# Construction of the distance-bias tables for the prompt's selected-block and window attention

A Trainium2 kernel in raw Bass, reviewed for correctness before it was run.

## The reference

~~~python
import jax
import jax.numpy as jnp
from jax import lax
import numpy as np
D_MODEL = 1024
BATCH = 1
SEQ = 1024
DEPTH = 1
DEC_BATCH = 8
DEC_SEQ = 4
PAST_LEN = 512
PAGE_SIZE = 128
NSA_HEADS = 8
NSA_KV_HEADS = 2
NSA_GROUP = NSA_HEADS // NSA_KV_HEADS
NSA_HEAD_DIM = 64
NSA_WIDTH = NSA_HEADS * NSA_HEAD_DIM
NSA_KV_WIDTH = NSA_KV_HEADS * NSA_HEAD_DIM
CMP_BLOCK = 32
CMP_STRIDE = 16
CMP_HIDDEN = 2 * NSA_HEAD_DIM
SEL_BLOCK = 64
SEL_TOPN = 16
WINDOW = 512
GLA_HEADS = 4
GLA_KEY_WIDTH = D_MODEL // 2
GLA_VAL_WIDTH = D_MODEL
GLA_DK = GLA_KEY_WIDTH // GLA_HEADS
GLA_DV = GLA_VAL_WIDTH // GLA_HEADS
GLA_GATE_RANK = 16
GLA_GATE_TAU = 16.0
GLA_CHUNK = 32
Q_BLOCK = 128
NORM_EPS = 1e-6
NEG_INF = -1e30
TINY = 1e-30
FORCE_BONUS = 1e4
IN_SIZES = (NSA_WIDTH, 6 * NSA_KV_WIDTH, 3 * NSA_HEADS, NSA_WIDTH, GLA_KEY_WIDTH, GLA_KEY_WIDTH, GLA_VAL_WIDTH, GLA_GATE_RANK, GLA_VAL_WIDTH, 2 * D_MODEL)
D_IN = NSA_WIDTH * 2 + 6 * NSA_KV_WIDTH + 3 * NSA_HEADS + 2 * GLA_KEY_WIDTH + 2 * GLA_VAL_WIDTH + GLA_GATE_RANK + 2 * D_MODEL
kernel_name = 'hybrid_nsa_gla_gated_merge_step'
F32 = jnp.float32
def _split_offsets():
    return tuple(int(o) for o in np.cumsum(np.array(IN_SIZES))[:-1])
def rms_norm(x, g):
    xf = x.astype(F32)
    xf = xf * lax.rsqrt(jnp.mean(xf * xf, axis=-1, keepdims=True) + NORM_EPS)
    return xf.astype(x.dtype) * g
def alibi_slopes():
    h = jnp.arange(1, NSA_HEADS + 1, dtype=F32)
    return jnp.exp2(-8.0 * h / NSA_HEADS).reshape(NSA_KV_HEADS, NSA_GROUP)
def alibi_bias(slopes, dist):
    return -slopes[:, :, None, None] * dist[..., None, None, :, :].astype(F32)
def masked_softmax(s, mask):
    s = jnp.where(mask, s, NEG_INF)
    p = jnp.where(mask, jnp.exp(s - jnp.max(s, axis=-1, keepdims=True)), 0.0)
    return p / jnp.maximum(jnp.sum(p, axis=-1, keepdims=True), TINY)
def attend(q, k, v, bias, mask):
    scale = q.shape[-1] ** -0.5
    s = jnp.einsum('...qgrd,...kgd->...grqk', q.astype(F32), k.astype(F32)) * scale + bias
    p = masked_softmax(s, mask)
    o = jnp.einsum('...grqk,...kgd->...qgrd', p, v.astype(F32))
    return o, p
def compress_blocks(x, pe, w1, w2):
    B, L, G, hd = x.shape
    n_cmp = (L - CMP_BLOCK) // CMP_STRIDE + 1
    idx = np.arange(n_cmp)[:, None] * CMP_STRIDE + np.arange(CMP_BLOCK)[None, :]
    blocks = x[:, idx] + pe[:, None, :]
    flat = blocks.transpose(0, 1, 3, 2, 4).reshape(B, n_cmp, G, CMP_BLOCK * hd)
    return jax.nn.silu(flat @ w1) @ w2
def cmp_block_end(L):
    n_cmp = (L - CMP_BLOCK) // CMP_STRIDE + 1
    return np.arange(n_cmp) * CMP_STRIDE + CMP_BLOCK - 1
def sel_overlap(n_cmp, n_sel):
    cs = np.arange(n_cmp)[:, None] * CMP_STRIDE
    ss = np.arange(n_sel)[None, :] * SEL_BLOCK
    ov = np.clip(np.minimum(cs + CMP_BLOCK, ss + SEL_BLOCK) - np.maximum(cs, ss), 0, None)
    return jnp.asarray((ov / CMP_BLOCK).astype(np.float32))
def to_sel_blocks(x):
    B, L, G, hd = x.shape
    n_sel = -(-L // SEL_BLOCK)
    xp = jnp.pad(x, ((0, 0), (0, n_sel * SEL_BLOCK - L), (0, 0), (0, 0)))
    return xp.reshape(B, n_sel, SEL_BLOCK, G, hd)
def nsa_cmp_slc(q, q_pos, kc, vc, cmp_end, ks_blocks, vs_blocks, slopes):
    B, Tq, G, R, hd = q.shape
    dist_c = q_pos[:, None] - cmp_end[None, :]
    o_cmp, p_cmp = attend(q, kc, vc, alibi_bias(slopes, dist_c), (dist_c >= 0)[None, None])
    n_sel = ks_blocks.shape[1]
    imp = jnp.einsum('bgrqc,cs->bgqs', p_cmp, sel_overlap(kc.shape[1], n_sel))
    blk = np.arange(n_sel)
    valid = blk[None, :] * SEL_BLOCK <= q_pos[:, None]
    forced = (blk[None, :] == 0) | (blk[None, :] == q_pos[:, None] // SEL_BLOCK)
    score = jnp.where(valid, imp + jnp.where(forced, FORCE_BONUS, 0.0), NEG_INF)
    _, idx = lax.top_k(score, min(SEL_TOPN, n_sel))
    n = idx.shape[-1]
    bi = jnp.arange(B)[:, None, None, None]
    gi = jnp.arange(G)[None, :, None, None]
    kg = ks_blocks.transpose(0, 3, 1, 2, 4)[bi, gi, idx].reshape(B, G, Tq, n * SEL_BLOCK, hd)
    vg = vs_blocks.transpose(0, 3, 1, 2, 4)[bi, gi, idx].reshape(B, G, Tq, n * SEL_BLOCK, hd)
    kpos = (idx[..., None] * SEL_BLOCK + jnp.arange(SEL_BLOCK)).reshape(B, G, Tq, n * SEL_BLOCK)
    dist_s = q_pos[None, None, :, None] - kpos
    s = (jnp.einsum('bqgrd,bgqkd->bgrqk', q.astype(F32), kg.astype(F32)) * hd ** -0.5
         - slopes[None, :, :, None, None] * dist_s[:, :, None].astype(F32))
    p = masked_softmax(s, (dist_s >= 0)[:, :, None])
    o_slc = jnp.einsum('bgrqk,bgqkd->bqgrd', p, vg.astype(F32))
    return o_cmp, o_slc
def window_attend(q, k, v, q_pos, k_pos, slopes):
    dist = q_pos[..., :, None] - k_pos[..., None, :]
    mask = (dist >= 0) & (dist < WINDOW) & (k_pos[..., None, :] >= 0)
    o, _ = attend(q, k, v, alibi_bias(slopes, dist), mask[..., None, None, :, :])
    return o
def window_prompt(q, k, v, slopes):
    B, T = k.shape[:2]
    nqb = T // Q_BLOCK
    band = np.arange(nqb)[:, None] * Q_BLOCK + np.arange(WINDOW + Q_BLOCK)[None, :]
    pad = ((0, 0), (WINDOW, 0), (0, 0), (0, 0))
    kb = jnp.pad(k, pad)[:, band]
    vb = jnp.pad(v, pad)[:, band]
    qb = q.reshape(B, nqb, Q_BLOCK, NSA_KV_HEADS, NSA_GROUP, NSA_HEAD_DIM)
    o = window_attend(qb, kb, vb, np.arange(T).reshape(nqb, Q_BLOCK), band - WINDOW, slopes)
    return o.reshape(B, T, NSA_KV_HEADS, NSA_GROUP, NSA_HEAD_DIM)
def gla_chunked(q, k, v, log_a, s0, chunk):
    B, T, H, dk = q.shape
    dv = v.shape[-1]
    n = T // chunk
    def to_chunks(a):
        return a.astype(F32).reshape(B, n, chunk, H, a.shape[-1]).transpose(1, 0, 2, 3, 4)
    qc, kc, vc, gc = to_chunks(q), to_chunks(k), to_chunks(v), to_chunks(log_a)
    b = jnp.cumsum(gc, axis=2)
    b_last = b[:, :, -1:]
    q_dec = qc * jnp.exp(b)
    k_inv = kc * jnp.exp(-b)
    k_tail = kc * jnp.exp(b_last - b)
    causal = np.tril(np.ones((chunk, chunk), dtype=bool))
    a_intra = jnp.where(causal, jnp.einsum('nbihd,nbjhd->nbhij', q_dec, k_inv), 0.0)
    o_intra = jnp.einsum('nbhij,nbjhv->nbihv', a_intra, vc)
    def step(S, xs):
        qd, kt, vv, bl = xs
        o_inter = jnp.einsum('bihd,bhdv->bihv', qd, S)
        S = jnp.exp(bl[:, 0])[..., None] * S + jnp.einsum('bjhd,bjhv->bhdv', kt, vv)
        return S, o_inter
    s_final, o_inter = lax.scan(step, s0.astype(F32), (q_dec, k_tail, vc, b_last))
    o = (o_intra + o_inter).transpose(1, 0, 2, 3, 4).reshape(B, T, H, dv)
    return o, s_final
def mixer_inputs(h, w_in, a_up, a_b):
    B, T, _ = h.shape
    (q, kv, gate, z_a, q_g, k_g, v_g, a_low, z_b, merge) = jnp.split(h @ w_in, _split_offsets(), axis=-1)
    q = q.reshape(B, T, NSA_KV_HEADS, NSA_GROUP, NSA_HEAD_DIM)
    kv = kv.reshape(B, T, 6, NSA_KV_HEADS, NSA_HEAD_DIM)
    gate = jax.nn.sigmoid(gate.astype(F32)).reshape(B, T, 3, NSA_KV_HEADS, NSA_GROUP)
    q_g = q_g.reshape(B, T, GLA_HEADS, GLA_DK) * GLA_DK ** -0.5
    k_g = k_g.reshape(B, T, GLA_HEADS, GLA_DK)
    v_g = v_g.reshape(B, T, GLA_HEADS, GLA_DV)
    log_a = (jax.nn.log_sigmoid((a_low @ a_up + a_b).astype(F32)) / GLA_GATE_TAU).reshape(B, T, GLA_HEADS, GLA_DK)
    return (q, kv[:, :, 0], kv[:, :, 1], kv[:, :, 2], kv[:, :, 3], kv[:, :, 4], kv[:, :, 5],
            gate, z_a, q_g, k_g, v_g, log_a, z_b, merge)
def mixer_outputs(x, o_cmp, o_slc, o_win, gate, z_a, o_gla, z_b, merge, gla_g, w_ba, w_bb, w_out):
    B, T, _ = x.shape
    o_nsa = gate[:, :, 0, :, :, None] * o_cmp + gate[:, :, 1, :, :, None] * o_slc + gate[:, :, 2, :, :, None] * o_win
    o_nsa = o_nsa.reshape(B, T, NSA_WIDTH).astype(x.dtype) * jax.nn.silu(z_a)
    o_g = o_gla * lax.rsqrt(jnp.mean(o_gla * o_gla, axis=-1, keepdims=True) + NORM_EPS)
    o_g = (o_g.astype(x.dtype) * gla_g).reshape(B, T, GLA_VAL_WIDTH) * jax.nn.silu(z_b)
    g_a, g_b = jnp.split(merge, 2, axis=-1)
    mix = jax.nn.sigmoid(g_a) * (o_nsa @ w_ba) + jax.nn.sigmoid(g_b) * (o_g @ w_bb)
    return x + mix @ w_out
def prompt_layer(x, lp, slopes):
    (g_norm, w_in, pk_pe, pk_w1, pk_w2, pv_pe, pv_w1, pv_w2, a_up, a_b, gla_g, w_ba, w_bb, w_out) = lp
    B, T, _ = x.shape
    h = rms_norm(x, g_norm)
    (q, k_cmp, v_cmp, k_slc, v_slc, k_win, v_win, gate, z_a, q_g, k_g, v_g, log_a, z_b, merge) = mixer_inputs(h, w_in, a_up, a_b)
    kc = compress_blocks(k_cmp, pk_pe, pk_w1, pk_w2)
    vc = compress_blocks(v_cmp, pv_pe, pv_w1, pv_w2)
    cmp_end = cmp_block_end(T)
    ks_blocks = to_sel_blocks(k_slc)
    vs_blocks = to_sel_blocks(v_slc)
    nqb = T // Q_BLOCK
    qb = q.reshape(B, nqb, Q_BLOCK, NSA_KV_HEADS, NSA_GROUP, NSA_HEAD_DIM).swapaxes(0, 1)
    posb = jnp.arange(T, dtype=jnp.int32).reshape(nqb, Q_BLOCK)
    def block_fn(args):
        qq, pp = args
        return nsa_cmp_slc(qq, pp, kc, vc, cmp_end, ks_blocks, vs_blocks, slopes)
    o_cmp, o_slc = lax.map(block_fn, (qb, posb))
    o_cmp = o_cmp.swapaxes(0, 1).reshape(B, T, NSA_KV_HEADS, NSA_GROUP, NSA_HEAD_DIM)
    o_slc = o_slc.swapaxes(0, 1).reshape(B, T, NSA_KV_HEADS, NSA_GROUP, NSA_HEAD_DIM)
    o_win = window_prompt(q, k_win, v_win, slopes)
    s0 = jnp.zeros((B, GLA_HEADS, GLA_DK, GLA_DV), F32)
    o_gla, s_gla = gla_chunked(q_g, k_g, v_g, log_a, s0, GLA_CHUNK)
    y = mixer_outputs(x, o_cmp, o_slc, o_win, gate, z_a, o_gla, z_b, merge, gla_g, w_ba, w_bb, w_out)
    keep = min(WINDOW, T)
    return y, (k_cmp, v_cmp, k_slc, v_slc, k_win[:, T - keep:], v_win[:, T - keep:], s_gla)
def gather_pages(pool, page_table):
    rows = pool[page_table]
    return rows.reshape(page_table.shape[0], page_table.shape[1] * pool.shape[1], pool.shape[2], pool.shape[3])
def sample_layer(x, lp, slopes, pk_cmp, pv_cmp, pk_slc, pv_slc, buf_k, buf_v, s_prev, page_table):
    (g_norm, w_in, pk_pe, pk_w1, pk_w2, pv_pe, pv_w1, pv_w2, a_up, a_b, gla_g, w_ba, w_bb, w_out) = lp
    DB, DS, _ = x.shape
    past = page_table.shape[1] * pk_cmp.shape[1]
    h = rms_norm(x, g_norm)
    (q, k_cmp, v_cmp, k_slc, v_slc, k_win, v_win, gate, z_a, q_g, k_g, v_g, log_a, z_b, merge) = mixer_inputs(h, w_in, a_up, a_b)
    q_pos = past + np.arange(DS)
    kc_all = jnp.concatenate([gather_pages(pk_cmp, page_table), k_cmp], axis=1)
    vc_all = jnp.concatenate([gather_pages(pv_cmp, page_table), v_cmp], axis=1)
    L = past + DS
    kc = compress_blocks(kc_all, pk_pe, pk_w1, pk_w2)
    vc = compress_blocks(vc_all, pv_pe, pv_w1, pv_w2)
    ks_blocks = to_sel_blocks(jnp.concatenate([gather_pages(pk_slc, page_table), k_slc], axis=1))
    vs_blocks = to_sel_blocks(jnp.concatenate([gather_pages(pv_slc, page_table), v_slc], axis=1))
    o_cmp, o_slc = nsa_cmp_slc(q, q_pos, kc, vc, cmp_block_end(L), ks_blocks, vs_blocks, slopes)
    w_buf = buf_k.shape[1]
    keys_w = jnp.concatenate([buf_k, k_win], axis=1)
    vals_w = jnp.concatenate([buf_v, v_win], axis=1)
    k_pos = past - w_buf + np.arange(w_buf + DS)
    o_win = window_attend(q, keys_w, vals_w, q_pos, k_pos, slopes)
    o_gla, s_gla = gla_chunked(q_g, k_g, v_g, log_a, s_prev, DS)
    y = mixer_outputs(x, o_cmp, o_slc, o_win, gate, z_a, o_gla, z_b, merge, gla_g, w_ba, w_bb, w_out)
    return y, (k_cmp, v_cmp, k_slc, v_slc, keys_w[:, DS:], vals_w[:, DS:], s_gla)
def setup_inputs(seed: int = 0) -> dict:
    key = jax.random.key(seed)
    ks = jax.random.split(key, 32)
    n_pages = PAST_LEN // PAGE_SIZE
    n_used = DEC_BATCH * n_pages
    n_pool = n_used + n_used // 4
    w_buf = min(WINDOW, PAST_LEN)
    G, hd = NSA_KV_HEADS, NSA_HEAD_DIM
    def nrm(k, shape, scale):
        return scale * jax.random.normal(k, shape, F32)
    pool_shape = (DEPTH, n_pool, PAGE_SIZE, G, hd)
    page_table = jax.random.permutation(ks[0], n_pool)[:n_used].reshape(DEC_BATCH, n_pages).astype(jnp.int32)
    return {
        'x_prompt': nrm(ks[1], (BATCH, SEQ, D_MODEL), 1.0),
        'x_sample': nrm(ks[2], (DEC_BATCH, DEC_SEQ, D_MODEL), 1.0),
        'cache_k_cmp': nrm(ks[3], pool_shape, 1.0),
        'cache_v_cmp': nrm(ks[4], pool_shape, 1.0),
        'cache_k_slc': nrm(ks[5], pool_shape, 1.0),
        'cache_v_slc': nrm(ks[6], pool_shape, 1.0),
        'cache_k_win': nrm(ks[7], (DEPTH, DEC_BATCH, w_buf, G, hd), 1.0),
        'cache_v_win': nrm(ks[8], (DEPTH, DEC_BATCH, w_buf, G, hd), 1.0),
        'state_gla': nrm(ks[9], (DEPTH, DEC_BATCH, GLA_HEADS, GLA_DK, GLA_DV), 1.0),
        'page_table': page_table,
        'norm_g': 1.0 + nrm(ks[10], (DEPTH, D_MODEL), 0.1),
        'w_in': nrm(ks[11], (DEPTH, D_MODEL, D_IN), D_MODEL ** -0.5),
        'phi_k_pe': nrm(ks[12], (DEPTH, CMP_BLOCK, hd), 0.1),
        'phi_k_w1': nrm(ks[13], (DEPTH, CMP_BLOCK * hd, CMP_HIDDEN), (CMP_BLOCK * hd) ** -0.5),
        'phi_k_w2': nrm(ks[14], (DEPTH, CMP_HIDDEN, hd), CMP_HIDDEN ** -0.5),
        'phi_v_pe': nrm(ks[15], (DEPTH, CMP_BLOCK, hd), 0.1),
        'phi_v_w1': nrm(ks[16], (DEPTH, CMP_BLOCK * hd, CMP_HIDDEN), (CMP_BLOCK * hd) ** -0.5),
        'phi_v_w2': nrm(ks[17], (DEPTH, CMP_HIDDEN, hd), CMP_HIDDEN ** -0.5),
        'gla_alpha_up': nrm(ks[18], (DEPTH, GLA_GATE_RANK, GLA_KEY_WIDTH), GLA_GATE_RANK ** -0.5),
        'gla_alpha_b': nrm(ks[19], (DEPTH, GLA_KEY_WIDTH), 0.1),
        'gla_norm_g': 1.0 + nrm(ks[20], (DEPTH, GLA_DV), 0.1),
        'w_branch_a': nrm(ks[21], (DEPTH, NSA_WIDTH, D_MODEL), NSA_WIDTH ** -0.5),
        'w_branch_b': nrm(ks[22], (DEPTH, GLA_VAL_WIDTH, D_MODEL), GLA_VAL_WIDTH ** -0.5),
        'w_out': nrm(ks[23], (DEPTH, D_MODEL, D_MODEL), D_MODEL ** -0.5),
        'final_norm_g': 1.0 + nrm(ks[24], (D_MODEL,), 0.1),
    }
def reference(x_prompt, x_sample, cache_k_cmp, cache_v_cmp, cache_k_slc, cache_v_slc, cache_k_win, cache_v_win,
              state_gla, page_table, norm_g, w_in, phi_k_pe, phi_k_w1, phi_k_w2, phi_v_pe, phi_v_w1, phi_v_w2,
              gla_alpha_up, gla_alpha_b, gla_norm_g, w_branch_a, w_branch_b, w_out, final_norm_g):
    slopes = alibi_slopes()
    y_p, y_s = x_prompt, x_sample
    prompt_new, sample_new = [], []
    for l in range(DEPTH):
        lp = (norm_g[l], w_in[l], phi_k_pe[l], phi_k_w1[l], phi_k_w2[l], phi_v_pe[l], phi_v_w1[l], phi_v_w2[l],
              gla_alpha_up[l], gla_alpha_b[l], gla_norm_g[l], w_branch_a[l], w_branch_b[l], w_out[l])
        y_p, st_p = prompt_layer(y_p, lp, slopes)
        y_s, st_s = sample_layer(y_s, lp, slopes, cache_k_cmp[l], cache_v_cmp[l], cache_k_slc[l], cache_v_slc[l],
                                 cache_k_win[l], cache_v_win[l], state_gla[l], page_table)
        prompt_new.append(st_p)
        sample_new.append(st_s)
    y_prompt = rms_norm(y_p, final_norm_g)
    y_sample = rms_norm(y_s, final_norm_g)
    (p_k_cmp, p_v_cmp, p_k_slc, p_v_slc, p_k_win, p_v_win, p_gla) = [jnp.stack(t) for t in zip(*prompt_new)]
    (s_k_cmp, s_v_cmp, s_k_slc, s_v_slc, s_k_win, s_v_win, s_gla) = [jnp.stack(t) for t in zip(*sample_new)]
    return (y_prompt, y_sample, p_k_cmp, p_v_cmp, p_k_slc, p_v_slc, p_k_win, p_v_win, p_gla,
            s_k_cmp, s_v_cmp, s_k_slc, s_v_slc, s_k_win, s_v_win, s_gla)
_drawn_inputs = setup_inputs
def setup_inputs(seed=0):
    import zlib
    import numpy as np
    out = dict(_drawn_inputs(seed))
    spreads = {}
    factors = {'cache_k_cmp': 4.797,
     'phi_k_pe': 8.0,
     'phi_k_w1': 4.198,
     'phi_k_w2': 4.131,
     'phi_v_pe': 6.509}
    for name, (base, spread) in spreads.items():
        noise = np.random.default_rng([zlib.crc32(name.encode()), seed]).standard_normal(out[name].shape)
        drawn = base * np.exp(spread * noise) if base else spread * noise
        out[name] = jnp.asarray(drawn.astype(out[name].dtype))
    for name, factor in factors.items():
        out[name] = (out[name] * factor).astype(out[name].dtype)
    return out
~~~

## The kernel before

This version passed the check below.

Parts that the change does not touch are left out, as marked.

~~~python
from contextlib import ExitStack
import concourse.bass as bass
from concourse import mybir
F32 = mybir.dt.float32
I32 = mybir.dt.int32
ALU = mybir.AluOpType
ACT = mybir.ActivationFunctionType
AX = mybir.AxisListType.X
P = 128
D = 1024
KT = D // P
SEQ = 1024
PT = SEQ // P
DB, DS = 8, 4
ST = DB * DS
TILES = PT + 1
TOK = SEQ + ST
NF = TOK // 3
PAST, PAGE, NPAGES, NPOOL = 512, 128, 4, 40
H, G, R, HD = 8, 2, 4, 64
CB, CS = 32, 16
NCP = (SEQ - CB) // CS + 1
NCS = (PAST + DS - CB) // CS + 1
WIN = 512
GH, DK, DV = 4, 128, 256
RANK, TAU = 16, 16.0
CH = 32
EPS, BIG, TINY = 1e-6, 1e30, 1e-30
NSLOT = 4
C_Q, C_KV, C_GATE, C_ZA = 0, 512, 1280, 1304
C_QG, C_KG, C_VG, C_AL, C_ZB, C_MRG = 1816, 2328, 2840, 3864, 3880, 4904
def rows_of(t):
    return P if t < PT else ST
def hybrid_step(nc, a, outs):
# ... lines 35 to 39 left out
    def sem(name):
        if name not in sem_names:
            sem_names[name] = spare.pop() if spare else ctx.enter_context(nc.semaphore(name))
# ... lines 43 to 45 left out
    def sb(stack, name, shape, dt=F32):
        return stack.enter_context(nc.sbuf_tensor(name, shape, dt))
    with ctx:
# ... lines 49 to 56 left out
        ps = ctx.enter_context(nc.psum_tensor("ps", [P, 8, 512], F32))
        o_spill = nc.dram_tensor("o_spill", [P, R, SEQ], F32, kind="Internal").ap()
        gate_spill = nc.dram_tensor("gate_spill", [DB, H, DS, 3], F32, kind="Internal").ap()
        orow_spill = nc.dram_tensor("orow_spill", [DB, H, DS, HD], F32, kind="Internal").ap()
# ... lines 61 to 161 left out
        NK = PAST + ST
# ... lines 163 to 168 left out
        NB = 4
        pgs = ExitStack()
        NPG = 6
# ... lines 172 to 175 left out
        def gather_cmp(pool, n):
            if n >= NPG:
                pool.wait_ge(sem("pT_done"), n - NPG + 1)
            src = a[("cache_k_cmp", "cache_v_cmp")[n // DB]].rearrange("o n (s j) g d -> (o n s) (j g d)", j=4)
            pool.indirect_dma_start(pages[:, n % NPG, :], None, src,
                                    bass.IndirectOffsetOnAxis(ap=idx[:, n % DB:n % DB + 1], axis=0))\
                .then_inc(sem(f"page_loaded{n % NPG}"), 16)
# ... lines 183 to 188 left out
        NFT = 9
        with nc.Block() as block:
            @block.tensor
            def _(pe):
# ... lines 193 to 251 left out
                for name in ("slc", "win"):
                    released[number[name]] = (sem("v_done"), TILES)
            @block.gpsimd
            def _(pool):
                pool.dma_start(ab_col, a["gla_alpha_b"].rearrange("o (k p) -> p (o k)", p=P),
# ... lines 257 to 283 left out
                link = linker(pool, "pool_link")
                link(nc.gpsimd.iota(pi, pattern=[[0, 1]], base=0, channel_multiplier=1))
                pool.wait_ge(sem("squares"), TILES)
                link(nc.gpsimd.iota(zx[:, 0:PAST].rearrange("p (j c) -> p j c", j=4), pattern=[[-1, 4], [-4, P]],
                                    base=PAST, channel_multiplier=0, allow_small_or_imprecise_dtypes=True))
                link(nc.gpsimd.iota(zx[:, PAST:NK].rearrange("p (b t) -> p b t", t=DS), pattern=[[0, DB], [-1, DS]],
                                    base=0, channel_multiplier=0, allow_small_or_imprecise_dtypes=True))
                link(nc.gpsimd.iota(bcols.rearrange("p (b t) -> p b t", t=DS), pattern=[[1, DB], [0, DS]],
                                    base=0, channel_multiplier=0, allow_small_or_imprecise_dtypes=True))
                link(nc.gpsimd.iota(zcb[:, :], pattern=[[-CS, NCS]], base=PAST - (CB - 1), channel_multiplier=0,
                                    allow_small_or_imprecise_dtypes=True))
                pool.sem_inc(sem("z_iota"), 1)
# ... lines 296 to 299 left out
            def _(dve):
# ... lines 301 to 320 left out
                for q in range(NPAGES):
                    rr = slice(32 * q, 32 * q + 32)
                    link(nc.vector.tensor_scalar(
                        idx[rr, :], pt_all[rr, :].rearrange("p (b g) -> p b g", g=NPAGES)[:, :, q],
                        32, None, ALU.mult))
                    ins = nc.vector.tensor_tensor(idx[rr, :], idx[rr, :], pbase[rr, :].to_broadcast([32, DB]),
                                                  ALU.add)
                    link(ins)
                dve.sem_inc(sem("idx_ready"), 1)
                dve.wait_ge(sem("z_iota"), 1)
                link(nc.vector.tensor_scalar(hi, pi, 3, None, ALU.bitwise_and))
                link(nc.vector.tensor_copy(t_row, hi))
                link(nc.vector.tensor_scalar(hi, pi, 5, None, ALU.logical_shift_right))
                link(nc.vector.tensor_copy(b_row, hi))
                link(nc.vector.tensor_scalar(hi, pi, 2, 7, ALU.logical_shift_right, ALU.bitwise_and))
                link(nc.vector.tensor_copy(hf, hi))
                link(nc.vector.tensor_scalar(m0, hf, float(R), None, ALU.is_lt))
                link(nc.vector.tensor_scalar(m1, hf, float(R), None, ALU.is_ge))
                link(nc.vector.tensor_scalar(hi, hi, -1, 126, ALU.mult, ALU.add))
                link(nc.vector.tensor_scalar(si, hi, 23, None, ALU.logical_shift_left))
                link(nc.vector.tensor_copy(sl_row, zcol[:, 2:3]))
                link(nc.vector.tensor_scalar(zcb[:, :], zcb[:, :], t_row, sl_row, ALU.add, ALU.mult))
                link(nc.vector.tensor_scalar(zx[:, :], zx[:, :], t_row, None, ALU.add))
                new = slice(PAST, NK)
                for gp in range(2):
                    for br in range(2):
                        zb = zbias[:, gp, br, :]
                        link(nc.vector.tensor_scalar(zb, zx[:, :], sl_row, None, ALU.mult))
                        link(nc.vector.tensor_scalar(zm[:, new], zx[:, new], 0.0, BIG, ALU.is_lt, ALU.mult))
                        link(nc.vector.tensor_tensor(zb[:, new], zb[:, new], zm[:, new], ALU.add))
                        link(nc.vector.tensor_scalar(zm[:, new], bcols, float(-NB * gp), b_row, ALU.add, ALU.not_equal))
                        link(nc.vector.tensor_scalar(zm[:, new], zm[:, new], BIG, None, ALU.mult))
                        link(nc.vector.tensor_tensor(zb[:, new], zb[:, new], zm[:, new], ALU.add))
                        if br == 1:
# ... lines 355 to 446 left out
        with nc.Block() as block:
            @block.tensor
            def _(pe):
# ... lines 450 to 518 left out
                second(1)
            @block.gpsimd
            def _(pool):
                for n in range(NPG, 2 * DB):
# ... lines 523 to 582 left out
                copy = lambda dst, src: nc.scalar.activation(dst, src, ACT.Copy)
                prompt, batches = regroup(copy, 1, "act")
                def activations(st):
                    kv, half = divmod(st, 2)
                    act.wait_ge(sem("cbias_ready"), kv + 1)
                    act.wait_ge(sem("hid_done"), st + 1)
                    if st == 2:
                        act.wait_ge(sem("c2_done"), 1)
                    spans = [(2, NCP * g, 64 * g, NCP) for g in range(G)] if half == 0 else []
                    spans += [(0, NSH * g, 128 + NS2 * g + NSH * half, NSH) for g in range(G)]
                    for bank, b0, c0, n in spans:
                        for i, func in enumerate((ACT.Identity, ACT.Sigmoid)):
                            nc.scalar.activation(hid[:, i, c0:c0 + n], ps[:, bank, b0:b0 + n], func,
                                                 bias=cbias[:, kv:kv + 1]).then_inc(sem("hid_read"), 1)
                batches(act, 0)
                prompt()
                batches(act, 1)
                activations(0)
                batches(act, 2)
                activations(1)
                batches(act, 3)
                activations(2)
                activations(3)
            @block.sync
            def _(sp):
                for kv in range(2):
                    sp.dma_start(w2[:, kv, :], a[("phi_k_w2", "phi_v_w2")[kv]][0]).then_inc(sem("w2_loaded"), 16)
                load_chunks(sp, "gqk0", "gv1")
        s2.close()
        pgs.close()
        s3 = ExitStack()
        NSP = 3
        sP = sb(s3, "sP", [P, NSP, G, SEQ])
        NPT = 3
        pPT = sb(s3, "pPT", [P, NPT, G, 512])
        bias = sb(s3, "bias", [P, 2, G, SEQ + P])
        cdist = sb(s3, "cdist", [P, 2, 512])
        stat = sb(s3, "stat", [P, 128])
        tmp = sb(s3, "tmp", [P, 2, 512])
        cbuf = sP[:, :, :, :].rearrange("p n g c -> p (n g c)")[:, 0:4096].rearrange("p (k n c) -> p k n c", k=4, n=2)
        cS, cD, cE, cP = (cbuf[:, k, :, :] for k in range(4))
        mcmp = (stat[:, 0:8], stat[:, 8:16])
        lcmp = (stat[:, 16:24], stat[:, 24:32])
        mcol = stat[:, 32:40]
        lcol = stat[:, 48:64].rearrange("p (n g b i) -> p n g b i", n=2, g=G, b=2)
        wcol = stat[:, 64:80].rearrange("p (n g b i) -> p n g b i", n=2, g=G, b=2)
        U = [(r, i, br) for r in range(R) for i in range(PT) for br in range(2)]
        cuts, ncut = [], 0
        for r, i, br in U:
            if i < 4:
                row = [(0, i + 1)]
            else:
                row = [(0, 4), (4, i - 3)] if br == 0 else [(0, 1), (1, 4)]
            cuts.append([(ncut + j, c, w) for j, (c, w) in enumerate(row)])
            ncut += len(row)
        def last_cut(n):
            return cuts[n][-1][0]
        def closes(n):
            return n >= 0 and n % 4 == 3
        def spread_before(m):
            return sum(last_cut(4 * j + 3) + 1 < m for j in range(4 * R))
        with nc.Block() as block:
            @block.tensor
            def _(pe):
                def cmp_scores(i):
                    if i >= 2:
                        pe.wait_ge(sem("cmp_scored"), i - 1)
                    for r in range(R):
                        mm = nc.tensor.matmul(ps[:, i % 2, P * r:P * r + P], qT[:, r, P * i:P * i + P],
                                              kc[:, :, :].rearrange("p g c -> p (g c)"), start=True, stop=True)
                    mm.then_inc(sem("cmp_qk"), 1)
                def cmp_turn(i):
                    pe.wait_ge(sem("cmp_probs"), i + 1)
                    if i >= 2:
                        pe.wait_ge(sem("cmp_pT"), i - 1)
                    for r in range(R):
                        mm = nc.tensor.transpose(ps[:, 4 + i % 2, P * r:P * r + P], cP[:, i % 2, P * r:P * r + P],
                                                 ident[:, :])
                    mm.then_inc(sem("cmp_T"), 1)
                def cmp_values(i):
                    pe.wait_ge(sem("cmp_pT"), i + 1)
                    if i >= 2:
                        pe.wait_ge(sem("cmp_out"), i - 1)
                    nc.tensor.matmul(ps[:, 6 + i % 2, :], vc[:, :], pPT[:, i % 2, 0, :], start=True, stop=True)\
                        .then_inc(sem("cmp_av"), 1)
                cmp_scores(0)
                cmp_scores(1)
                for i in range(PT + 1):
                    if i < PT:
                        cmp_turn(i)
                    if i + 2 < PT:
                        cmp_scores(i + 2)
                    if i >= 1:
                        cmp_values(i - 1)
                def scores(n):
                    r, i, br = U[n]
                    k0 = 0 if br == 0 else max(0, i - WIN // P)
                    if n == 0:
                        pe.wait_ge(sem("cmp_scored"), PT)
                    for m, c, w in cuts[n]:
                        if m >= 2:
                            pe.wait_ge(sem("scored"), 2 * (m - 1))
                        for g in range(G):
                            rows = slice(HD * g, HD * g + HD)
                            mm = nc.tensor.matmul(ps[:, 2 * (m % 2) + g, 0:P * w], qT[rows, r, P * i:P * i + P],
                                                  kT[rows, br, P * (k0 + c):P * (k0 + c + w)], start=True, stop=True)
                        mm.then_inc(sem("qk_done"), 1)
                def transposes(n, m, c, w):
                    if m == 0:
                        pe.wait_ge(sem("cmp_pT"), PT)
                    for g in range(G):
                        pe.wait_ge(sem("probs"), 2 * n + g + 1)
                        if m >= 1:
                            pe.wait_ge(sem(("pT_act", "pT_dve")[g]), m)
                        if g == 0 and n >= 4:
                            pe.wait_ge(sem("w_copied"), spread_before(m))
                        for k in range(w):
                            mm = nc.tensor.transpose(ps[:, 4 + g, P * k:P * k + P],
                                                     sP[:, n % NSP, g, P * (c + k):P * (c + k) + P], ident[:, :])
                        mm.then_inc(sem("pT_ready"), 1)
                def values(n, m, c, w):
                    r, i, br = U[n]
                    k0 = 0 if br == 0 else max(0, i - WIN // P)
                    j = n // 4
                    col = P * (2 * br + i % 2)
                    if m == 0:
                        pe.wait_ge(sem("cmp_out"), PT)
                    if n % 4 == 0 and c == 0 and j >= 2:
                        pe.wait_ge(sem("O_out"), j - 1)
                    pe.wait_ge(sem("pT_act"), m + 1)
                    pe.wait_ge(sem("pT_dve"), m + 1)
                    for k in range(w):
                        first = c + k == 0
                        last = m == last_cut(n) and k == w - 1
                        for g in range(G):
                            mm = nc.tensor.matmul(
                                ps[HD * g:HD * g + HD, 6 + j % 2, col:col + P],
                                vtok[:, k0 + c + k, P * br + HD * g:P * br + HD * g + HD],
                                pPT[:, m % NPT, g, P * k:P * k + P], start=first, stop=last)
                    mm.then_inc(sem("av_done"), 1)
                def spread(j):
                    pe.wait_ge(sem("w_ready"), j + 1)
                    pe.wait_ge(sem("pT_act"), min(last_cut(4 * j + 3) + 2, ncut))
                    for br in range(2):
                        for i in range(2):
                            col = P * (2 * br + i)
                            for g in range(G):
                                mm = nc.tensor.matmul(ps[HD * g:HD * g + HD, 4, col:col + P],
                                                      wcol[:, j % 2, g, br, i:i + 1].to_broadcast([P, HD]), ident[:, :],
                                                      start=True, stop=True)
                    mm.then_inc(sem("w_spread"), 1)
                scores(0)
                scores(1)
                ahead = [(n, m, c, w) for n in range(len(U)) for m, c, w in cuts[n]]
                for n, m, c, w in ahead:
                    transposes(n, m, c, w)
                    if m >= 1:
                        values(*ahead[m - 1])
                    if c == 0 and closes(n - 1):
                        spread((n - 1) // 4)
                    if m == last_cut(n) and n + 2 < len(U):
                        scores(n + 2)
                values(*ahead[-1])
                spread(4 * R - 1)
            @block.gpsimd
            def _(pool):
                link = linker(pool, "pool_link")
                pool.wait_ge(sem("slopes"), H)
                for i in range(PT):
                    if i >= 2:
                        pool.wait_ge(sem("cmp_scored"), i - 1)
                    v = cdist[:, i % 2, :].rearrange("p (h c) -> p h c", h=H)
                    link(nc.gpsimd.iota(v, pattern=[[0, H], [-CS, 64]], base=P * i - (CB - 1), channel_multiplier=1,
                                        allow_small_or_imprecise_dtypes=True))
                    link(nc.gpsimd.tensor_tensor(v, v, slope[:, :].unsqueeze(2).to_broadcast([P, H, 64]), ALU.mult))
                    nc.gpsimd.affine_select(out=v, in_=v, compare_op=ALU.is_ge, fill=BIG, base=P * i - (CB - 1),
                                            pattern=[[0, H], [-CS, 64]], channel_multiplier=1)\
                        .then_inc(sem("cbias"), 1)
                def biases(r):
                    if r >= 2:
                        pool.wait_ge(sem("scored"), 2 * (last_cut(16 * (r - 1) - 1) + 1))
                    for g in range(G):
                        bs, bw = bias[:, r % 2, g, 0:SEQ], bias[:, r % 2, g, SEQ:SEQ + P]
                        link(nc.gpsimd.iota(bs, pattern=[[-1, SEQ]], base=SEQ - P, channel_multiplier=1,
                                            allow_small_or_imprecise_dtypes=True))
                        link(nc.gpsimd.tensor_scalar(bs, bs, 2.0 ** -(R * g + r + 1), None, ALU.mult))
                        link(nc.gpsimd.affine_select(out=bw, in_=bs[:, SEQ - P - WIN:SEQ - WIN], compare_op=ALU.is_gt,
                                                     fill=BIG, base=0, pattern=[[1, P]], channel_multiplier=-1))
                        nc.gpsimd.affine_select(out=bs[:, SEQ - P:SEQ], in_=bs[:, SEQ - P:SEQ], compare_op=ALU.is_ge,
                                                fill=BIG, base=0, pattern=[[-1, P]], channel_multiplier=1)\
                            .then_inc(sem("bias_ready"), 1)
                def add(j):
                    r, ip = divmod(j, 4)
                    o = oTn[:, r, 2 * P * ip:2 * P * ip + 2 * P]
                    t = tmp[:, j % 2, :]
                    pool.wait_ge(sem("O_out"), j + 1)
                    link(nc.gpsimd.tensor_tensor(t[:, 0:2 * P], t[:, 0:2 * P], t[:, 2 * P:4 * P], ALU.add))
                    nc.gpsimd.tensor_tensor(o, o, t[:, 0:2 * P], ALU.add).then_inc(sem("o_added"), 1)
                biases(0)
                biases(1)
                pool.wait_ge(sem("cmp_out"), PT)
                for j in range(4 * R):
                    if j % 4 == 1 and 1 < j // 4 + 1 < R:
                        biases(j // 4 + 1)
                    add(j)
            @block.vector
            def _(dve):
                link = linker(dve, "dve_link")
                v8 = lambda ap: ap.rearrange("p (h c) -> p h c", h=H)
                rg = lambda ap: ap.rearrange("p (r g) -> p r g", g=G)
                wide = lambda ap: ap.unsqueeze(2).to_broadcast([P, H, 64])
                def cmp_score(i):
                    dve.wait_ge(sem("cmp_qk"), i + 1)
                    dve.wait_ge(sem("cbias"), i + 1)
                    if i >= 2:
                        dve.wait_ge(sem("cmp_exp"), i - 1)
                    t = cS[:, i % 2, :]
                    nc.vector.tensor_tensor(t, ps[:, i % 2, :], cdist[:, i % 2, :], ALU.add).then_inc(sem("cmp_scored"), 1)
                    dve.wait_ge(sem("cmp_scored"), i + 1)
                    m = mcmp[i % 2]
                    if i >= 2:
                        dve.wait_ge(sem("cmp_sub"), i - 1)
                    link(nc.vector.tensor_reduce(m, v8(t), AX, ALU.min))
                    nc.vector.tensor_tensor(v8(cD[:, i % 2, :]), v8(t), wide(m), ALU.subtract)\
                        .then_inc(sem("cmp_sub"), 1)
                def cmp_weights(i):
                    e = cE[:, i % 2, :]
                    dve.wait_ge(sem("cmp_exp"), i + 1)
                    if P * i < CB - 1:
                        link(nc.vector.scalar_tensor_tensor(out=e, in0=cS[:, i % 2, :], scalar=0.5 * BIG, in1=e,
                                                            op0=ALU.is_lt, op1=ALU.mult))
                    l = lcmp[i % 2]
                    if i >= 2:
                        dve.wait_ge(sem("cmp_probs"), i - 1)
                    link(nc.vector.tensor_reduce(l, v8(e), AX, ALU.add))
                    link(nc.vector.tensor_scalar(l, l, TINY, None, ALU.max))
                    link(nc.vector.reciprocal(l, l))
                    link(nc.vector.tensor_tensor(rg(l), rg(l), gate[:, i, 0:8].rearrange("p (g r) -> p r g", g=G), ALU.mult))
                    if i >= 2:
                        dve.wait_ge(sem("cmp_T"), i - 1)
                    nc.vector.tensor_tensor(v8(cP[:, i % 2, :]), v8(e), wide(l), ALU.mult).then_inc(sem("cmp_probs"), 1)
                cmp_score(0)
                cmp_score(1)
                for i in range(PT):
                    cmp_weights(i)
                    if i + 2 < PT:
                        cmp_score(i + 2)
                def score(n):
                    r, i, br = U[n]
                    if n == 0:
                        dve.wait_ge(sem("cmp_T"), PT)
                    if n % 16 == 0:
                        dve.wait_ge(sem("bias_ready"), 2 * (r + 1))
                    if n >= NSP:
                        dve.wait_ge(sem("pT_ready"), 2 * (last_cut(n - NSP) + 1))
                    nk = cuts[n][-1][1] + cuts[n][-1][2]
                    for m, c, w in cuts[n]:
                        dve.wait_ge(sem("qk_done"), m + 1)
                        b0 = SEQ if br == 1 and nk == 5 and c == 0 else SEQ - P * (nk - c)
                        for g in range(G):
                            low = mcol[:, 2 * (n % 4) + g:2 * (n % 4) + g + 1]
                            if c > 0:
                                dve.wait_ge(sem("scored"), 2 * m + g - 1)
                            nc.vector.tensor_tensor_reduce(
                                sP[:, n % NSP, g, P * c:P * (c + w)], ps[:, 2 * (m % 2) + g, 0:P * w],
                                bias[:, r % 2, g, b0:b0 + P * w], 1.0, 3e38 if c == 0 else low, ALU.add, ALU.min, low)\
                                .then_inc(sem("scored"), 1)
                def copies(n):
                    for m, c, w in cuts[n]:
                        dve.wait_ge(sem("pT_ready"), 2 * m + 2)
                        if m >= NPT:
                            dve.wait_ge(sem("av_done"), m - NPT + 1)
                        nc.vector.tensor_copy(pPT[:, m % NPT, 1, 0:P * w], ps[:, 5, 0:P * w]).then_inc(sem("pT_dve"), 1)
                        if c == 0 and closes(n - 1):
                            drain((n - 1) // 4)
                def weigh(j):
                    r, ip = divmod(j, 4)
                    if j >= 2:
                        dve.wait_ge(sem("w_spread"), j - 1)
                    dve.wait_ge(sem("probs"), 8 * j + 8)
                    for g in range(G):
                        l, w = lcol[:, j % 2, g, :, :], wcol[:, j % 2, g, :, :]
                        link(nc.vector.tensor_scalar(w, l, TINY, None, ALU.max))
                        link(nc.vector.reciprocal(w, w))
                        ins = nc.vector.tensor_tensor(w, w, gate[:, 2 * ip:2 * ip + 2, 8 + R * g + r:24:8].rearrange(
                            "p i b -> p b i"), ALU.mult)
                        if g == 0:
                            link(ins)
                    ins.then_inc(sem("w_ready"), 1)
                def drain(j):
                    dve.wait_ge(sem("w_copied"), j + 1)
                    dve.wait_ge(sem("av_done"), last_cut(4 * j + 3) + 1)
                    nc.vector.tensor_tensor(tmp[:, j % 2, :], tmp[:, j % 2, :], ps[:, 6 + j % 2, :], ALU.mult)\
                        .then_inc(sem("O_out"), 1)
                score(0)
                score(1)
                for n in range(len(U) + 1):
                    if closes(n):
                        weigh(n // 4)
                    if n < len(U):
                        copies(n)
                    else:
                        drain(4 * R - 1)
                    if n + 2 < len(U):
                        score(n + 2)
            @block.scalar
            def _(act):
                copy = lambda dst, src: nc.scalar.activation(dst, src, ACT.Copy)
                def cmp_exp(i):
                    act.wait_ge(sem("cmp_sub"), i + 1)
                    if i >= 2:
                        act.wait_ge(sem("cmp_probs"), i - 1)
                    nc.scalar.activation(cE[:, i % 2, :], cD[:, i % 2, :], ACT.Exp, scale=-1.0).then_inc(sem("cmp_exp"), 1)
                def cmp_copy(i):
                    act.wait_ge(sem("cmp_T"), i + 1)
                    if i >= 2:
                        act.wait_ge(sem("cmp_av"), i - 1)
                    copy(pPT[:, i % 2, 0, :], ps[:, 4 + i % 2, :]).then_inc(sem("cmp_pT"), 1)
                def cmp_store(i):
                    act.wait_ge(sem("cmp_av"), i + 1)
                    copy(oTn[:, :, P * i:P * i + P], ps[:, 6 + i % 2, :].rearrange("p (r c) -> p r c", r=R))\
                        .then_inc(sem("cmp_out"), 1)
                cmp_exp(0)
                cmp_exp(1)
                for i in range(PT):
                    cmp_copy(i)
                    if i + 2 < PT:
                        cmp_exp(i + 2)
                    if i >= 1:
                        cmp_store(i - 1)
                cmp_store(PT - 1)
                def probs(n):
                    r, i, br = U[n]
                    w = P * (cuts[n][-1][1] + cuts[n][-1][2])
                    j = n // 4
                    if n % 4 == 0 and j >= 2:
                        act.wait_ge(sem("w_ready"), j - 1)
                    act.wait_ge(sem("scored"), 2 * (last_cut(n) + 1))
                    for g in range(G):
                        p = sP[:, n % NSP, g, 0:w]
                        nc.scalar.activation(p, p, ACT.Exp, bias=mcol[:, 2 * (n % 4) + g:2 * (n % 4) + g + 1], scale=-1.0,
                                             accum_out=lcol[:, j % 2, g, br, i % 2:i % 2 + 1]).then_inc(sem("probs"), 1)
                def copies(n):
                    for m, c, w in cuts[n]:
                        act.wait_ge(sem("pT_ready"), 2 * m + 1)
                        if m >= NPT:
                            act.wait_ge(sem("av_done"), m - NPT + 1)
                        copy(pPT[:, m % NPT, 0, 0:P * w], ps[:, 4, 0:P * w]).then_inc(sem("pT_act"), 1)
                        if c == 0 and closes(n - 1):
                            spread((n - 1) // 4)
                def spread(j):
                    act.wait_ge(sem("w_spread"), j + 1)
                    if j >= 2:
                        act.wait_ge(sem("o_added"), j - 1)
                    copy(tmp[:, j % 2, :], ps[:, 4, :]).then_inc(sem("w_copied"), 1)
                probs(0)
                for n in range(len(U)):
                    if n + 1 < len(U):
                        probs(n + 1)
                    copies(n)
                spread(4 * R - 1)
            @block.sync
            def _(sp):
                sp.wait_ge(sem("o_added"), 4 * R)
        s3.close()
        cleared = retire("cmp_qk", "cmp_scored", "cmp_sub", "cmp_exp", "cmp_probs", "cmp_T", "cmp_pT", "cmp_av", "cmp_out",
                         "cbias", "qk_done", "scored", "probs", "pT_ready", "pT_act", "pT_dve", "av_done", "w_ready",
                         "w_spread", "w_copied", "O_out", "o_added", "bias_ready")
        s4 = ExitStack()
        Qb = sb(s4, "Qb", [P, DB, 32])
        kp = sb(s4, "kp", [P, 2, 4, 512])
# ... lines 954 to 963 left out
        ZU = [(0, 2), (1, 2)] + [(gp, br) for gp in range(2) for br in range(2)]
        PU = [(gp, br) for gp, br in ZU if br < 2]
        def fetch(eng, n):
            gp, br = PU[n]
            for dst, name, slc, win in ((kp, "kp", a["cache_k_slc"], a["cache_k_win"]),
# ... lines 969 to 973 left out
                for b in range(NB):
                    B = NB * gp + b
                    if br == 0:
                        ins = eng.indirect_dma_start(
                            dst[:, n % 2, b, :], None, slc.rearrange("o n (s j) g d -> (o n s) (j g d)", j=4),
                            bass.IndirectOffsetOnAxis(ap=idx[:, B:B + 1], axis=0))
                    else:
# ... lines 981 to 990 left out
        with nc.Block() as block:
            @block.tensor
            def _(pe):
# ... lines 994 to 1052 left out
                for u in range(len(ZU)):
                    if u + 1 < len(ZU):
                        front(u + 1)
                    back(u)
            @block.gpsimd
            def _(pool):
                link = linker(pool, "pool_link")
                link(nc.gpsimd.memset(Qb[:, :, :], 0.0))
                pool.sem_inc(sem("Qb_zero"), 1)
                fetch(pool, 0)
                fetch(pool, 2)
            @block.vector
            def _(dve):
# ... lines 1066 to 1090 left out
                def back(u):
                    gp, br = ZU[u]
                    dve.wait_ge(sem("z_probs"), u + 1)
                    link(nc.vector.tensor_scalar(w0, zsum[u % 2], TINY, None, ALU.max))
                    link(nc.vector.reciprocal(w0, w0))
                    gcol = (1, 2, 0)[br]
# ... lines 1097 to 1155 left out
        NCH = SEQ // CH
# ... lines 1157 to 1167 left out
        S = sb(s5, "S", [P, 2, DV])
# ... lines 1169 to 1178 left out
        AT = e1[:, 0:SEQ]
# ... lines 1180 to 1183 left out
        with nc.Block() as block:
            @block.tensor
            def _(pe):
# ... lines 1187 to 1271 left out
                core(GH - 1)
            @block.gpsimd
            def _(pool):
                link = linker(pool, "pool_link")
                pool.dma_start(aup[32:48, :], a["gla_alpha_up"][0]).then_inc(sem("aup_loaded"), 16)
                for m in (reset, bmr, bmt, Wk):
                    f = m[tuple([slice(None)] * len(m.shape))]
                    nc.gpsimd.memset(f, 0.0 if m is Wk else 1.0).then_inc(sem("g_ones"), 1)
                nc.gpsimd.tensor_copy(tris[:, :], tri[0:ST, 0:ST]).then_inc(sem("g_ones"), 1)
                nc.gpsimd.memset(dec[:, :, 0:1], 1.0).then_inc(sem("g_ones"), 1)
                pool.wait_ge(sem("g_ones"), 6)
                link(nc.gpsimd.memset(reset[:, 0:SEQ:CH], 0.0))
                link(nc.gpsimd.memset(reset[:, SEQ:TOK:DS], 0.0))
                keep = lambda out, base, pattern, cm: link(nc.gpsimd.affine_select(
                    out=out, in_=out, compare_op=ALU.is_ge, fill=0.0, base=base, pattern=pattern, channel_multiplier=cm))
                keep(bmr[:, :, :], 0, [[-DS, DB], [1, ST]], 0)
# ... lines 1288 to 1466 left out
        NZ = 12
        with nc.Block() as block:
# ... lines 1469 to 1508 left out
            def _(dve):
# ... lines 1510 to 1515 left out
                NG = GH * PT
# ... lines 1517 to 1522 left out
                for f in range(NZ):
# ... lines 1524 to 1535 left out
                    for j in range(3):
# ... lines 1537 to 1539 left out
                        nc.vector.scalar_tensor_tensor(out=ogT[:, f - 4, c], in0=ps[:, 6 + j % 2, 0:w],
                                                       scalar=gn_col[:, f % 2:f % 2 + 1], in1=z[:, c],
                                                       op0=ALU.mult, op1=ALU.mult).then_inc(sem("oT_copied"), 1)
            @block.gpsimd
            def _(pool):
                pool.memset(gss[:, :], 1.0).then_inc(sem("gss_ones"), 1)
# ... lines 1546 to 1638 left out
        FR = mybir.dt.float32r
# ... lines 1640 to 1754 left out
_INS = ["x_prompt", "x_sample", "cache_k_cmp", "cache_v_cmp", "cache_k_slc", "cache_v_slc", "cache_k_win",
# ... lines 1756 to 1758 left out
_OUTS = ([(1, SEQ, D), (DB, DS, D)] + [(1, 1, SEQ, G, HD)] * 4 + [(1, 1, WIN, G, HD)] * 2 + [(1, 1, GH, DK, DV)]
         + [(1, DB, DS, G, HD)] * 4 + [(1, DB, WIN, G, HD)] * 2 + [(1, DB, GH, DK, DV)])
def kernel(**inputs):
# ... lines 1762 to 1767 left out
    for name in _INS:
        x = _np.ascontiguousarray(inputs[name])
        arrays[f"in_{name}"] = x
        args[name] = nc.dram_tensor(f"in_{name}", x.shape, _mybir.dt.from_np(x.dtype), kind="ExternalInput").ap()
    outs = [nc.dram_tensor(f"out_{i}", shape, F32, kind="ExternalOutput").ap() for i, shape in enumerate(_OUTS)]
# ... lines 1773 to 1776 left out
~~~

## The change

The GpSimd engine builds, for each head pair `r`, two bias tables that the prompt's selected-block and window scores add to the negated, scaled q·k products. An iota writes the query-key distance, a multiply by the head's power-of-two ALiBi slope turns it into a penalty, and two `affine_select` calls put `BIG` in the causal corner and the window corner. The tables are double-buffered over `r` and are built ahead of the VectorE pass that takes the row minimum. The change sets the exponent from which each head's slope is computed.

~~~diff
--- before.py
+++ after.py
@@ -764,9 +764,9 @@
                     for g in range(G):
                         bs, bw = bias[:, r % 2, g, 0:SEQ], bias[:, r % 2, g, SEQ:SEQ + P]
                         link(nc.gpsimd.iota(bs, pattern=[[-1, SEQ]], base=SEQ - P, channel_multiplier=1,
                                             allow_small_or_imprecise_dtypes=True))
-                        link(nc.gpsimd.tensor_scalar(bs, bs, 2.0 ** -(R * g + r + 1), None, ALU.mult))
+                        link(nc.gpsimd.tensor_scalar(bs, bs, 2.0 ** -(R * g + r + 2), None, ALU.mult))
                         link(nc.gpsimd.affine_select(out=bw, in_=bs[:, SEQ - P - WIN:SEQ - WIN], compare_op=ALU.is_gt,
                                                      fill=BIG, base=0, pattern=[[1, P]], channel_multiplier=-1))
                         nc.gpsimd.affine_select(out=bs[:, SEQ - P:SEQ], in_=bs[:, SEQ - P:SEQ], compare_op=ALU.is_ge,
                                                 fill=BIG, base=0, pattern=[[-1, P]], channel_multiplier=1)\
~~~

## The check

The check is the build for the chip, then a run in the instruction-level simulator with its race detector on. The run must end, and the outputs must be finite and agree with the reference within bounds. The ways it can end:

A. it passes
B. a data race: two accesses to the same memory (SBUF, PSUM or DRAM) that nothing orders, a PSUM bank conflict among them
C. a semaphore race: a wait that different increments can meet, or an increment or clear that is not ordered with a wait and can change what the wait sees
D. deadlock or hang: instructions wait on each other for ever, whether the build finds the cycle, the simulator stops, or the run times out
E. NaN or inf turns up in an output or on the way
F. wrong values: finite, but they differ from the reference by more than the check allows
G. a read of memory that was never written or still holds another tile's data, or an access out of bounds
H. the build refuses the kernel: no space, an operand or instruction that the hardware rules do not allow, or a check of the builder such as low-precision accumulation
I. the chip stops the program with an error

## The review, before the run

The edit replaces one immediate in a GpSimd `tensor_scalar`. Instructions, operands, shapes, engines and semaphore calls are the same as in the version that passed.

**Ordering of `bias`.** GpSimd writes slot `r % 2` and VectorE reads it in `tensor_tensor_reduce`.
- `score` waits `bias_ready >= 2 * (r + 1)` at `n % 16 == 0`. Each `biases(r)` gives two increments, one per `g`, so four calls give 8 and the last wait is for 8.
- Reuse at `r >= 2` waits on `scored` for `2 * (last_cut(16 * (r - 1) - 1) + 1)`. That covers every cut of the units of `r - 2`, the previous user of the slot.
- Within a `g`, iota, multiply and first select each go through `link`, as before. The final select increments `bias_ready`. Safe.

**Other synchronisation.** `qk_done`, `probs`, `pT_*`, `av_done`, `w_*` and `O_out` do not depend on the immediate. PSUM banks 0 to 3 for scores, 4 and 5 for transposes and 6 and 7 for outputs are unchanged. No new race, deadlock or semaphore ambiguity arises.

**Bounds, uninitialised data, build.** `bs` is fully written by the iota, and `bw` is filled from `bs[:, SEQ - P - WIN:SEQ - WIN]`, which is columns 384 to 511. An fp32 power-of-two immediate is legal. Safe.

**Masks and finiteness.** The `BIG` fills follow the multiply, so the slope does not scale them. Row minima come from live keys, and `exp(min - s)` stays at most 1. The diagonal is always live, so `lcol` is at least of order one. No NaN or inf.

**Geometry.** The iota gives `p + 896 - c`. The last key block starts at column 896, so the value is `p - k`, the true distance in tokens. It carries no factor of two that a smaller slope could compensate.

**Slope value: the least trusted place.** The reference uses `exp2(-8.0 * h / NSA_HEADS)` with `h = 1..8`, reshaped to `(2, 4)`. Head `(g, r)` has `h = 4g + r + 1`, so its slope is `2 ** -(4g + r + 1)`, from 2^-1 to 2^-8.

The new line has `2.0 ** -(R * g + r + 2)`, which gives 2^-2 to 2^-9. Every head's slope is halved, and `(g=1, r=3)` gets 2^-9, a slope no head in the reference has.

The decode path in the same kernel agrees with the reference. It forms `126 - hf` and shifts left by 23. For `hf = 0` that is the bit pattern of 0.5, so its slope is `2^-(hf+1)`.

Nothing downstream restores the factor. `tensor_tensor_reduce` uses scale 1.0 with `ALU.add`, and the exponential uses `scale=-1.0`. Softmax removes a constant shift but not a halved slope. For head 0 at distance 2 the penalty goes from 1.0 to 0.5, so the relative weight goes from 0.37 to 0.61.

**Is the difference visible?** Without score noise, weights at slopes s and s/2 give output difference variance of about s/12 against s/2. That is about 40% of the head output's rms.
- Both the selected-block branch (all 16 blocks are taken) and the window branch are affected.
- With score noise, averaged over heads, the head-output difference variance is near 0.02.
- Passing through the gates (about 0.5 each), `silu(z_a)`, `w_branch_a`, `sigmoid(g_a)` and `w_out` leaves about 0.03 rms on a `y_prompt` of rms 1.
- Peaks over a million elements reach about 0.2.

An fp32 comparison should not tolerate that. Token 0 has one key and is unaffected. The compressed branch uses the separate `slope` tile. Decode outputs, caches and GLA states are untouched. The only way to pass would be a very loose bound on `y_prompt`.

Chances: A 5%, B 0.5%, C 0.3%, D 0.3%, E 0.4%, F 92.5%, G 0.4%, H 0.4%, I 0.2%.

Forecast: F

## The result

The version gave wrong values.

~~~text
output 0 (1, 1024, 1024): relative error 2.770e-02 (under 2e-2 is asked for); farthest at (0, 43, 551): 1.5967586040496826 for 1.3431072235107422
output 1 (8, 4, 1024): relative error 1.601e-06 (under 2e-2 is asked for); farthest at (5, 2, 49): -2.119084358215332 for -2.1190977096557617
output 2 (1, 1, 1024, 2, 64): relative error 2.307e-06 (under 2e-2 is asked for); farthest at (0, 0, 365, 0, 35): -3.516018867492676 for -3.516040563583374
output 3 (1, 1, 1024, 2, 64): relative error 2.301e-06 (under 2e-2 is asked for); farthest at (0, 0, 474, 1, 11): -4.733298301696777 for -4.733323574066162
output 4 (1, 1, 1024, 2, 64): relative error 2.300e-06 (under 2e-2 is asked for); farthest at (0, 0, 710, 0, 27): -3.783719539642334 for -3.783745288848877
output 5 (1, 1, 1024, 2, 64): relative error 2.291e-06 (under 2e-2 is asked for); farthest at (0, 0, 710, 0, 9): -3.5265586376190186 for -3.526582956314087
output 6 (1, 1, 512, 2, 64): relative error 2.200e-06 (under 2e-2 is asked for); farthest at (0, 0, 326, 0, 35): 3.3846781253814697 for 3.3847007751464844
output 7 (1, 1, 512, 2, 64): relative error 2.199e-06 (under 2e-2 is asked for); farthest at (0, 0, 326, 0, 5): 3.373314619064331 for 3.3733367919921875
output 8 (1, 1, 4, 128, 256): relative error 4.427e-06 (under 2e-2 is asked for); farthest at (0, 0, 3, 26, 89): 10.080330848693848 for 10.080415725708008
output 9 (1, 8, 4, 2, 64): relative error 2.149e-06 (under 2e-2 is asked for); farthest at (0, 5, 2, 0, 50): 2.583958625793457 for 2.5839755535125732
output 10 (1, 8, 4, 2, 64): relative error 2.138e-06 (under 2e-2 is asked for); farthest at (0, 3, 3, 0, 58): 3.3517963886260986 for 3.351814031600952
output 11 (1, 8, 4, 2, 64): relative error 2.124e-06 (under 2e-2 is asked for); farthest at (0, 5, 2, 1, 4): 2.454429864883423 for 2.4544460773468018
output 12 (1, 8, 4, 2, 64): relative error 2.040e-06 (under 2e-2 is asked for); farthest at (0, 3, 3, 0, 51): -2.7555627822875977 for -2.7555792331695557
output 13 (1, 8, 512, 2, 64): relative error 1.904e-07 (under 2e-2 is asked for); farthest at (0, 5, 510, 1, 57): 3.060246467590332 for 3.0602669715881348
output 14 (1, 8, 512, 2, 64): relative error 1.941e-07 (under 2e-2 is asked for); farthest at (0, 5, 510, 1, 45): -2.83642840385437 for -2.8364484310150146
output 15 (1, 8, 4, 128, 256): relative error 4.099e-06 (under 2e-2 is asked for); farthest at (0, 3, 0, 39, 128): -13.576462745666504 for -13.576602935791016
~~~

## Why

**The fault.** The changed line in `biases(r)` is `link(nc.gpsimd.tensor_scalar(bs, bs, 2.0 ** -(R * g + r + 2), None, ALU.mult))`. The number negated in its exponent is one too large, so every ALiBi slope of the prompt's selected-block and window branches is halved.

The reference builds `jnp.exp2(-8.0 * h / NSA_HEADS)` for `h` from 1 to 8 with `NSA_HEADS = 8`, reshaped to two groups of four. Head `(g, r)` has `h = 4g + r + 1`, so its slope is `2 ** -(4g + r + 1)`. With `R = 4` the old line gave exactly this, 2^-1 to 2^-8. The new line gives 2^-2 to 2^-9.

**How it reaches the output.** The iota with `base=SEQ - P`, pattern `[[-1, SEQ]]` and `channel_multiplier=1` writes `896 - c + p`. In the last key block, which starts at column 896, that is query position minus key position in whole tokens. No spare factor of two sits there.

The window corner `bw` is selected from `bs` after the multiply, so its live entries are halved too. The `BIG` fills also follow the multiply and keep their value, so the masks are right and everything stays finite.

VectorE adds the table in `tensor_tensor_reduce` with scale 1.0, and ScalarE takes `ACT.Exp` with `scale=-1.0`. Each live key's score is therefore wrong by half of slope times distance. That error differs from key to key, so the softmax division does not remove it. For head (0, 0) the penalty at distance 2 falls from 1.0 to 0.5, and the weight relative to distance 0 rises from 0.37 to 0.61.

**Agreement with the message.** Only output 0, `y_prompt`, is out of bounds: 2.770e-02 against 2e-2. The farthest element is at token 43, in query tile 0. There `cuts` gives one cut of width 1 and `b0 = SEQ - P`, in both branches. The 44 live keys all carry the halved penalty. The difference at that element is about 0.25.

Output 1, the decode result, is at 1.601e-06. Decode builds its slopes elsewhere, from `126 - hf` shifted left by 23, which is `2 ** -(hf + 1)`. The prompt caches and the prompt GLA state (outputs 2 to 8) lie between 2.1e-06 and 4.5e-06, and none of them reads `bias`. The fault is thus confined to the prompt's attention.

**The repair.** No separate repair is shown. The smallest is to write the exponent as it was:

`link(nc.gpsimd.tensor_scalar(bs, bs, 2.0 ** -(R * g + r + 1), None, ALU.mult))`

This gives back the version before the change, which passed the check; a run of it as a repair is not shown (not run). It cures the arithmetic rather than silencing the check. The neighbouring iota, both `affine_select` calls and every wait on `scored` and `bias_ready` have nothing to do with the fault.

**Not settled.** The output does not separate the share of the two branches or of single heads. The error exceeds the bound by a factor of about 1.4 only, so whether other inputs would also be rejected is not known (not run).

## On a chip

The same halved slopes would be applied on a chip, with nothing in the change to raise an error, because the kernel multiplies by the wrong constant and no ordering or hardware rule is involved. This rests on the code; the Trainium skill's "GPSIMD Engine Reference" adds that ordinary elementwise work there is computed in fp32, so the wrong power of two is applied as written. No chip run is shown.

## The review in hindsight

The review was right, and one step decided it: it worked out the slope of head `(g, r)` from the reference and set it beside the immediate, "The new line has `2.0 ** -(R * g + r + 2)`, which gives 2^-2 to 2^-9." It also closed two ways out. The iota is a true token distance, and nothing between the table and the exponential restores the factor. The bit pattern in the decode path served as a second witness for the right exponent.

Its estimate of the size was also close. It gave about 0.03 rms and peaks of about 0.2; the run gave a relative error of 2.770e-02 and, at the farthest element, a difference of about 0.25.

One real weakness remains. "An fp32 comparison should not tolerate that" assumed a tight bound that it had not been given. The bound was 2e-2, so its own estimate left little room. It did name a loose bound as the only way to pass, but 92.5% for F was somewhat firmer than that margin supported.

## What to carry to other kernels

When a change touches a constant in a formula, derive that constant from the reference for the first and last index, and compare it with any other path in the kernel that computes the same quantity. Then ask whether a later step cancels the error: softmax removes a shift common to a whole row, not a term that grows with distance. Estimate the size at the checked output as well, because a halved slope in two of three attention branches came out here at only about 1.4 times the bound.
